# A change to a kernel

A Trainium2 kernel in raw Bass. Each change is traced through the code before it is run; then its result is given, and at the end why.

## The inputs

From the reference program:

~~~python
D_MODEL = 1024
BATCH = 1
SEQ = 512
DEPTH = 2
D_RNN = 1024
RNN_BLOCKS = 16
RNN_BLOCK = D_RNN // RNN_BLOCKS
CONV_WIDTH = 4
LRU_C = 8.0
N_HEADS = 16
QK_NOPE = 64
QK_ROPE = 32
V_HEAD = 64
Q_LORA = 384
KV_LORA = 256
ROPE_THETA = 10000.0
Q_BLOCK = 128
D_MIX = N_HEADS * V_HEAD
IN_WIDTH = 2 * D_RNN + Q_LORA + KV_LORA + QK_ROPE + 2 * D_MIX
D_FF = 3 * D_MODEL
FFN_CONV_WIDTH = 3
ALPHA = (2 * DEPTH) ** 0.25
BETA = (8 * DEPTH) ** -0.25
EPS = 1e-6
NEG_INF = -1e30
HY_WIDTH = D_MODEL // 4
HY_GROUPS = 4
ATT_WIDTH = D_MODEL // 2
ATT_HEADS = 4
ATT_HEAD_DIM = ATT_WIDTH // (2 * ATT_HEADS)
POOL_WINDOWS = (2, 4, 8, 16)
POOL_WIDTH = D_MODEL - HY_WIDTH - ATT_WIDTH
POOL_GROUP = POOL_WIDTH // len(POOL_WINDOWS)
IN_WIDTH_2 = 3 * HY_WIDTH + 3 * ATT_WIDTH + POOL_WIDTH
ROPE_THETA_2 = 500000.0
ROPE_DIM = ATT_HEAD_DIM // 4
HY_EMB = 33
HY_BANDS = (HY_EMB - 1) // 2
HY_FILTER_HIDDEN = 64
HY_DECAY_TARGET = 1e-2
HY_FAST_DECAY = 0.3
HY_SLOW_DECAY = 1.5
HY_SHIFT = 0.0
def setup_inputs(seed=0):
    out = dict(first_inputs(seed))
    for name, value in second_inputs(seed + 1).items():
        if name != "x":
            out[name + "_2"] = value
    return out
def setup_inputs(seed=0):
    import zlib
    import numpy as np
    out = dict(_drawn_inputs(seed))
    spreads = {}
    factors = {'gx_b': 8.0,
     'ga_b': 27.099,
     'q_norm_g': 8.0,
     'kv_norm_g': 8.0,
     'ffn_conv_b': 3.672,
     'hy_conv_b_2': 3.948,
     'hy_fb1_2': 6.194,
     'hy_freq1_2': 5.392,
     'hy_fb2_2': 4.656,
     'hy_freq2_2': 5.101,
     'att_lq1_2': 7.924,
     'att_lk1_2': 5.522,
     'att_lk2_2': 11.13,
     'att_subln_g_2': 3.466,
     'pool_b_2': 7.706,
     'pool_scale_2': 4.454,
     'moe_bgc_2': 7.952,
     'moe_bgf_2': 25.298,
     'ple_bg_2': 26.165,
     'att_lq2_2': 4.401}
    for name, (base, spread) in spreads.items():
        noise = np.random.default_rng([zlib.crc32(name.encode()), seed]).standard_normal(out[name].shape)
        drawn = base * np.exp(spread * noise) if base else spread * noise
        out[name] = jnp.asarray(drawn.astype(out[name].dtype))
    for name, factor in factors.items():
        out[name] = (out[name] * factor).astype(out[name].dtype)
    return out
~~~

## The kernel

This version passes the check below. Parts that the changes do not touch are left out, as marked.

~~~python
from contextlib import ExitStack
import numpy as np
import concourse.bass as bass
from concourse import mybir
F32 = mybir.dt.float32
F32R = mybir.dt.float32r
I32 = mybir.dt.int32
ALU = mybir.AluOpType
ACT = mybir.ActivationFunctionType
AXX = mybir.AxisListType.X
ds = bass.ds
P = 128
S = 512
D = 1024
DEPTH = 2
HEAD = 1
C8 = D // P
# ... lines 18 to 24 left out
EPS1 = 1e-6
PAIRS = HEADS // 2
RAW = 4
SPLIT = 2
# ... lines 29 to 39 left out
DOWN_PER = FC // 8
# ... lines 41 to 52 left out
TWO_PI = 6.283185307179586
# ... lines 54 to 59 left out
    at, out = 0, {}
# ... lines 61 to 67 left out
CST, NCST = columns([("ident", P), ("mask", P), ("invf", 1), ("sign", 1)])
class Count:
    def __init__(self, sem):
        self.sem, self.n, self.off = sem, 0, 0
    def inc(self, ins):
        ins.then_inc(self.sem, 1)
        self.n += 1
    def now(self):
        return self.off + self.n
    def step(self, eng, ins):
        self.inc(ins)
        eng.wait_ge(self.sem, self.now())
    def enter(self, i, per):
        self.base, self.off, self.per = self.n, i * per, per
    def leave(self, times):
        assert self.n == self.base + self.per, (self.n, self.base, self.per)
        self.off, self.n = 0, self.base + self.per * times
# ... lines 85 to 92 left out
    def at(self, name, kb, shape, dt=F32):
        size = int(np.prod(shape[1:])) * 4
        off = self.base + int(kb * 1024)
        assert off + size <= self.end, (name, off + size - self.end)
        return self.nc.alloc_sbuf_tensor_at(name, shape, dt, offset=off)
class Shared:
    def __init__(self, nc, mem, ps):
        self.ps = ps
        self.xh = mem.at("xh", 0, [P, C8, S], F32R)
        self.xl = mem.at("xl", 16, [P, C8, S], F32R)
        self.ring = mem.at("ring", 32, [P, RAW, 8 * P])
        self.wh = mem.at("wh", 48, [P, SPLIT, 8, P], F32R)
        self.wl = mem.at("wl", 56, [P, SPLIT, 8, P], F32R)
        self.z = mem.at("z", 64, [P, C8, S])
        self.par2 = mem.at("par2", 200, [P, NPAR2])
        self.ones_d = mem.at("ones_d", 207.25, [P, P])
        self.eps = mem.at("eps", 207.0625, [P, 4])
# ... lines 110 to 118 stand in the diff
    g.sem_inc(sem["w_turn"], 1)
    raw = sh.ring[:, slot, :]
    hi, lo = (t.rearrange("p a b -> p (a b)") for t in apart or (sh.wh[:, split_slot, :, :], sh.wl[:, split_slot, :, :]))
# ... lines 122 to 134 stand in the diff
        turns = (stop - u) // RAW
        if u % RAW or not turns:
            sp.wait_ge(sem["w_split"], u + 1)
            load_unit(sp, sem, ring, d_w, u % RAW, first + (u + RAW))
            u += 1
            continue
        with sp.Fori(0, turns) as i:
            for j in range(RAW):
                sp.wait_ge(sem["w_split"], i * RAW + (u + j + 1))
                load_unit(sp, sem, ring, d_w, j, i * RAW + (first + u + j + RAW))
        u += turns * RAW
def split_units(g, nc, sem, sh, start, stop):
    def split(n, arrived, slot, split_slot):
        if arrived is not None:
            g.wait_ge(sem[f"w_in{slot}"], arrived)
        g.wait_ge(sem["unit_done"], n + 1)
        split_unit(g, nc, sem, sh, slot, split_slot, n - SPLIT)
    n = start
    while n < stop:
        turns = (stop - n) // RAW
        if n < RAW:
# ... lines 156 to 158 left out
        if n % RAW or not turns:
            split(n, n // RAW * 16, n % RAW, n % SPLIT)
            n += 1
            continue
        with g.Fori(0, turns) as i:
            for j in range(RAW):
                split(i * RAW + (n + j), i * 16 + n // RAW * 16, j, j % SPLIT)
        n += turns * RAW
def split_apart(g, nc, sem, sh, n, apart):
    if n >= RAW:
        g.wait_ge(sem[f"w_in{n % RAW}"], n // RAW * 16)
    split_unit(g, nc, sem, sh, n % RAW, None, n - SPLIT, apart)
def three(nc, out, wh, wl, xh, xl, first, last, **kw):
    nc.tensor.matmul(out, wh, xh, start=first, stop=False, **kw)
    nc.tensor.matmul(out, wh, xl, start=False, stop=False, **kw)
    return nc.tensor.matmul(out, wl, xh, start=False, stop=last, **kw)
def unit_products(pe, nc, sem, sh, xh, xl, bank, n, parity, first=True, last=True, ready=None, order=range(8), apart=None):
    pe.wait_ge(sem["w_split"], n + 1)
    wh, wl = apart or (sh.wh[:, parity, :, :], sh.wl[:, parity, :, :])
    for k in order:
        if ready is not None and k in ready:
            pe.wait_ge(sem[ready[k][0]], ready[k][1])
        mm = three(nc, bank, wh[:, k, :], wl[:, k, :], xh[:, k, :], xl[:, k, :],
                   first and k == order[0], last and k == order[-1])
    mm.then_inc(sem["unit_done"], 1)
def two_units(pe, nc, sem, sh, xh, xl, banks, n, parity, ready, order=tuple(range(C8)), at_first=1):
    pe.wait_ge(sem["w_split"], n + 2)
    for i, k in enumerate(order):
        pe.wait_ge(sem["x_ready"], ready + max(i + 1, at_first))
# ... lines 188 to 194 left out
    def at(name, value):
        return value + layer * per_layer[name]
    return at
def shifted_norm(nc, sem, sh, r, z0, x0, t0, ident, ones_c, ones_d, eps, eps_copy, gain, shift, sqb, sqa, za, tk, of_x):
    ps, z, xh, xl = sh.ps, sh.z, sh.xh, sh.xl
# ... lines 200 to 203 left out
    class Tensor:
        def first_mean(self, pe):
            pe.wait_ge(sem["z_ready"], z0 + 1)
            nc.tensor.matmul(ps_shift, ones_c, z[:, 0, :], start=True, stop=True).then_inc(sem["shift_mm"], 1)
# ... lines 208 to 231 left out
    class Vector:
        def before(self, dve, do, m):
# ... lines 234 to 239 left out
            V.scalar_tensor_tensor(z[:, m, :], xl[:, m, :], ALPHA, ps_res, ALU.mult, ALU.add).then_inc(sem["t_taken"], 1)
# ... lines 241 to 243 left out
        def add(self, dve, do, m, bank):
# ... lines 245 to 250 left out
            if m == 1:
                dve.wait_ge(sem["shift_mm"], r + 1)
                for k in range(2):
                    V.tensor_tensor(z[:, k, :], z[:, k, :], ps_shift, ALU.subtract).then_inc(sem["zs_ready"], 1)
# ... lines 255 to 287 left out
    class Scalar:
        def residual(self, act, m):
            if m:
                act.wait_ge(sem["t_taken"], t0 + m)
            nc.scalar.activation(ps_res, xh[:, m, :], ACT.Copy, scale=ALPHA).then_inc(sem["t_ready"], 1)
        def root_there(self, act):
            nc.scalar.activation(eps_copy, eps, ACT.Sqrt).then_inc(sem["sqrt_there"], 1)
# ... lines 295 to 301 left out
        def root(self, act):
            act.wait_ge(sem["var_ready"], r + 1)
            nc.scalar.activation(std, var, ACT.Sqrt, bias=eps).then_inc(sem["std_there"], 1)
        def normalise(self, act):
            for k in range(C8):
                act.wait_ge(sem["zn_ready"], r * C8 + k + 1)
                nc.scalar.activation(xh[:, k, :], z[:, k, :], ACT.Identity, scale=gain(k), bias=shift(k))
                nc.scalar.activation(z[:, k, :], z[:, k, :], ACT.Identity, scale=gain(k), bias=shift(k)).then_inc(sem["xa_ready"], 1)
    class Pool:
# ... lines 311 to 318 left out
        def low_parts(self, g):
            for k in range(C8):
                g.wait_ge(sem["xa_ready"], x0 + k + 1)
                nc.gpsimd.tensor_tensor(xl[:, k, :], z[:, k, :], xh[:, k, :], ALU.subtract).then_inc(sem["x_ready"], 1)
    return Tensor(), Vector(), Scalar(), Pool()
def entry_sums(nc, sem, sh, r, x0, ident, ones_d, bias, shift_b, eps, sqb, sqa, tk):
    ps, z = sh.ps, sh.z
    ps_bias, ps_sums, ps_sq, ps_sq7, ps_delta = ps[:, 7, 256:256 + C8], ps[:, 1, 0:4 * C8], ps[:, 3, 0:4], ps[:, 2, 0:4], ps[:, 4, :]
    delta, square, var, std, rstd, part = (tk[:, n, :] for n in range(6))
    class Tensor:
        def mean_bias(self, pe):
            nc.tensor.matmul(ps_bias, ones_d, bias, start=True, stop=True).then_inc(sem["bias_mm"], 1)
        def sums(self, pe):
# ... lines 332 to 335 left out
            for k in range(C8):
                pe.wait_ge(sem["xa_ready"], x0 + k + 1)
# ... lines 338 to 364 left out
    class Scalar:
        def rows(self, act, gain, zn):
            def square(k):
                act.wait_ge(sem["xa_ready"], x0 + k + 1)
# ... lines 369 to 371 left out
            for k in range(C8 + 1):
                if k < C8:
                    act.wait_ge(sem["zn_ready"], zn + k + 1)
                    nc.scalar.activation(z[:, k, :], z[:, k, :], ACT.Identity, scale=gain(k), bias=shift_b[:, k:k + 1]
                                         ).then_inc(sem["xa_ready"], 1)
# ... lines 377 to 379 left out
            nc.scalar.activation(std, var, ACT.Sqrt, bias=eps).then_inc(sem["std_there"], 1)
# ... lines 381 to 390 left out
def entry_norm(nc, sem, sh, ident, par, g0, b0, tk):
    ps, z, xh, xl = sh.ps, sh.z, sh.xh, sh.xl
# ... lines 393 to 397 left out
    def vector(dve, do):
# ... lines 399 to 402 left out
        for k in range(C8):
            V.tensor_tensor(z[:, k, :], z[:, k, :], ps_rstd, ALU.mult).then_inc(sem["in_rows"], 1)
            if k + 2 < C8:
                do(V.tensor_tensor(z[:, k + 2, :], z[:, k + 2, :], ps_delta, ALU.subtract))
    def scalar(act):
        for k in range(C8):
            act.wait_ge(sem["in_rows"], k + 1)
            g, b = par[:, g0 + k:g0 + k + 1], par[:, b0 + k:b0 + k + 1]
            nc.scalar.activation(xh[:, k, :], z[:, k, :], ACT.Identity, scale=g, bias=b)
            nc.scalar.activation(z[:, k, :], z[:, k, :], ACT.Identity, scale=g, bias=b).then_inc(sem["xa_ready"], 1)
    def pool(g):
        for k in range(C8):
            g.wait_ge(sem["xa_ready"], k + 1)
            nc.gpsimd.tensor_tensor(xl[:, k, :], z[:, k, :], xh[:, k, :], ALU.subtract).then_inc(sem["x_ready"], 1)
    return tensor, vector, scalar, pool
LN_SEMS = ["z_ready", "sqrt_there", "xa_ready", "x_ready"]
SHIFT_SEMS = ["shift_mm", "zs_ready", "t_ready", "t_taken", "sq_part", "sq_acc", "za_ready", "sum_part", "sum_mm", "sqs_part", "sqs_mm", "delta_ready", "var_ready",
              "std_there", "rstd_there", "delta_mm", "rstd_mm", "zn_ready"]
STREAM_SEMS = [f"w_in{j}" for j in range(RAW)] + ["w_turn", "w_hi", "w_split", "unit_done"]
def reduce_angle(dve, nc, step, r, ang, n):
    step.step(dve, nc.vector.tensor_scalar(n, ang, 1.0 / TWO_PI, MAGIC, ALU.mult, ALU.add))
    step.step(dve, nc.vector.tensor_scalar(n, n, -MAGIC, None, ALU.add))
    step.step(dve, nc.vector.scalar_tensor_tensor(r, n, -PI2_A, ang, ALU.mult, ALU.add))
    step.step(dve, nc.vector.scalar_tensor_tensor(r, n, -PI2_B, r, ALU.mult, ALU.add))
    step.step(dve, nc.vector.scalar_tensor_tensor(r, n, -PI2_C, r, ALU.mult, ALU.add))
    step.step(dve, nc.vector.tensor_scalar(r, r, PI_DOWN, -PI_DOWN, ALU.min, ALU.max))
def first_block(nc, mem, sh, d_x, d_pos, d_cst, d_w, d_gw, d_par, d_par2):
    with ExitStack() as ctx:
        ps, xh, xl = sh.ps, sh.xh, sh.xl
        at = mem.at
# ... lines 433 to 440 left out
        vals = at("vals", 112, [P, 4, D])
# ... lines 442 to 444 left out
        gw = at("gw", 64, [P, PAIRS, 2, P])
        lat_sq = at("lat_sq", 166, [P, KVC + QC, S])
        av = at("av", 128, [P, PAIRS, S])
        m2a = at("m2a", 164, [P, EARLY, S])
        m2b = at("m2b", 188, [P, PAIRS - EARLY, S])
# ... lines 450 to 456 stand in the diff
        tb = at("tb", 164, [P, S])
        tga = at("tga", 194, [P, S])
        stat = at("stat", 192, [P, 2, S])
        osb = at("osb", 192, [P, 4, P])
        tmp = at("tmp", 196, [P, 2, S])
        rope = at("rope", 200, [P, S])
        pars = [at("par_0", 202, [P, NPAR1]), at("par_1", 205.6875, [P, NPAR1])]
        cst, ones_d, eps, par2, tk, apart_next = sh.cst, sh.ones_d, sh.eps, sh.par2, sh.tk, sh.apart
# ... lines 465 to 468 left out
        sqb = at("sqb", 176, [P, 2, S])
        sqa = at("sqa", 180, [P, S])
        za = at("za", 182, [P, S])
        ones_c = at("ones_c", 203.1875, [P, P])
        apart_x = (at("apart_xh", 80, [P, C8, P], F32R)[:, :, :], at("apart_xl", 84, [P, C8, P], F32R)[:, :, :])
# ... lines 474 to 480 stand in the diff
                 "v_mm", "v_ready", "q_mm", "k_mm", "qn_ready", "qr_ready", "k_ready", "s_mm", "nmax_ready", "p_ready",
                 "t_mm", "pt_ready", "o_mm", "o_ready", "y_mm", "y_taken", "merged", "gb_sig", "ga_sig",
                 "ff_tap", "ff_conv", "ff_gelu", "ff_done", "bias_mm"])
        sem, sem_range = sems(nc, ctx, names)
        def chunk(t, k):
# ... lines 486 to 488 left out
        def col(layer, name, k=0):
# ... lines 490 to 510 left out
        ident = cst[:, CST["ident"][0]:CST["ident"][0] + P]
        mask = cst[:, CST["mask"][0]:CST["mask"][0] + P]
        norms = [shifted_norm(nc, sem, sh, 2 * layer + n, (2 * layer + n) * C8, (2 * layer + n) * C8, layer * C8, ident, ones_c[:, :],
                              ones_d[:, :], eps[:, 3:4], eps[:, 2:3],
                              lambda k, layer=layer, n=n: col(layer, f"ln{n + 1}_g", k), lambda k, layer=layer, n=n: col(layer, f"ln{n + 1}_b", k),
                              sqb, sqa[:, :], za[:, :], tk, n == 1) for layer in range(DEPTH) for n in range(2)]
        ln2_b = PAR1["ln2_b"][0]
        entry = entry_sums(nc, sem, sh, 2 * DEPTH, (2 * DEPTH - 1) * C8, ident, ones_d[:, :], pars[DEPTH - 1][:, ln2_b:ln2_b + C8],
                           shift_b[:, :], eps[:, 0:1], sqb, sqa[:, :], tk)
        pos = at("pos", 196, [P, S], I32)
# ... lines 521 to 574 stand in the diff
                    at = counts(layer, PER1)
                    gates_from = U_X // 2
                    if layer:
                        stream_units(sp, sem, sh.ring, d_w, 0, layer * U1, layer * U1 + gates_from)
                        sp.wait_ge(sem["x_ready"], at("x_ready", 0))
                    sp.dma_start(gw[:, :, :, :], d_gw[layer * PAIRS:layer * PAIRS + PAIRS].rearrange("a p (k m) -> p a k m", m=P)
                                 ).then_inc(sem["gw_in"], 16)
                    stream_units(sp, sem, sh.ring, d_w, 0, layer * U1 + (gates_from if layer else 0), layer * U1 + U_DOWN + 3 * DOWN_PER)
                    if layer == DEPTH - 1:
                        sp.wait_ge(sem["shift_mm"], 2 * DEPTH)
                        sp.dma_start(par2[:, :], d_par2[0:1].rearrange("a p n -> p (a n)")).then_inc(sem["par_in"], 16)
                    stream_units(sp, sem, sh.ring, d_w, 0, layer * U1 + U_DOWN + 3 * DOWN_PER, layer * U1 + U1)
                sp.wait_ge(sem["par_in"], 16 * DEPTH + 16)
                for j in range(SPLIT, RAW):
# ... lines 589 to 595 stand in the diff
                        norm = norms[2 * layer + n][3]
                        for m in range(C8 - 1):
                            upto = layer * U1 + first + (m + 1) * per_chunk + SPLIT
                            split_units(g, nc, sem, sh, split, upto)
                            norm.add_squares(g, m)
                            split = upto
                        upto = layer * U1 + first + C8 * per_chunk + SPLIT
                        split_units(g, nc, sem, sh, split, upto)
                        last = layer + n == DEPTH
                        split_apart(g, nc, sem, sh, upto, apart_next if last else apart_x if n else apart_up)
                        if last:
                            entry[3].add_squares(g)
                        else:
                            norm.low_parts(g)
                        split = upto + 1
            @block.tensor
            def _(pe):
                pe.sem_inc(sem["unit_done"], SPLIT)
                for layer in range(DEPTH):
                    at = counts(layer, PER1)
                    def unit(bank, n, parity, xh=sh.xh, xl=sh.xl, **kw):
                        unit_products(pe, nc, sem, sh, xh, xl, bank, at("w_split", n), parity, **kw)
                    if layer:
                        two_units(pe, nc, sem, sh, xh, xl, (ps[:, 0, :], ps[:, 1, :]), layer * U1, 0, at("x_ready", -C8))
# ... lines 620 to 626 stand in the diff
                            mm = nc.tensor.matmul(ps[:, 4, :], ones_d[:, :], lat_sq[:, k, :], start=(k == 0), stop=(k == KVC - 1))
                        mm.then_inc(sem["lat_mm"], 1)
                        for k in range(QC):
                            mm = nc.tensor.matmul(ps[:, 5, :], ones_d[:, :], lat_sq[:, KVC + k, :], start=(k == 0), stop=(k == QC - 1))
                        mm.then_inc(sem["lat_mm"], 1)
# ... lines 632 to 638 left out
                    def values(c):
                        n = U_V + c
                        pe.wait_ge(sem["w_split"], at("w_split", n + 1))
                        for t in range(4):
                            tok = slice(t * P, t * P + P)
# ... lines 644 to 647 left out
                            for k in range(KVC):
                                wh, wl = (w[:, n % 2, 4 * k:4 * k + 4, :].rearrange("p a b -> p (a b)") for w in (sh.wh, sh.wl))
                                mm = three(nc, ps[:, v_bank(t), :], lat_h[:, k, tok], lat_l[:, k, tok], wh, wl,
                                           k == 0, k == KVC - 1)
                            mm.then_inc(sem["unit_done" if t == 3 else "v_mm"], 1)
                    for m in range(C8):
# ... lines 654 to 657 left out
                        unit(ps[:, x_bank(m), :], U_X + m, (U_X + m) % 2)
                        if m == 0:
                            latent_sums()
                        if m == 2:
                            pe.wait_ge(sem["gw_in"], at("gw_in", 16))
# ... lines 663 to 669 left out
                    def project_q(pp, half, bank):
                        n = qk_unit(pp)
                        for c in range(QC):
                            mm = three(nc, ps[:, bank, :], sh.wh[:, n % 2, half * 3 + c, :], sh.wl[:, n % 2, half * 3 + c, :],
# ... lines 674 to 681 left out
                    def half_gate(bank, n, half):
                        if half == 0:
                            pe.wait_ge(sem["w_split"], at("w_split", n + 1))
# ... lines 685 to 725 left out
                    def project_early(p):
                        n = qk_unit(p + 1)
                        pe.wait_ge(sem["w_split"], at("w_split", n + 1))
# ... lines 729 to 742 left out
                    pe.wait_ge(sem["w_split"], at("w_split", U_QK0 + 1))
# ... lines 744 to 790 left out
                    for m in range(C8):
                        if m >= 4:
                            pe.wait_ge(sem["z_ready"], at("z_ready", m - 3))
                        unit(ps[:, m % 4, :], U_OUT + m, m % 2, merged_h, merged_l,
                             ready={C8 - 1: ("merged", at("merged", PAIRS))} if m == 0 else None)
# ... lines 796 to 798 left out
                    def up_tile(i, j, alone=False):
                        pe.wait_ge(sem["ff_conv"], at("ff_conv", i * 4 + j + 1))
                        for half in range(2):
                            unit(ps[:, 2 * j + half, :], i * 8 + (U_UP + 2 * j + half), half, apart=apart_up if alone and not half else None)
                    pe.wait_ge(sem["ff_conv"], at("ff_conv", 1))
                    two_units(pe, nc, sem, sh, xh, xl, (ps[:, 0, :], ps[:, 1, :]), at("w_split", U_UP), U_UP % 2, at("x_ready", 0))
# ... lines 805 to 810 left out
                    for m in range(C8):
                        if m >= 4:
                            pe.wait_ge(sem["z_ready"], at("z_ready", C8 + m - 3))
                        for q in range(DOWN_PER):
                            if m == 0:
                                pe.wait_ge(sem["ff_done"], at("ff_done", HEAD + FC * (q + 1) // DOWN_PER))
                            unit(ps[:, m % 4, :], U_DOWN + m * DOWN_PER + q, (m * DOWN_PER + q) % 2,
                                 hid_h[:, q * 8:q * 8 + 8, :], hid_l[:, q * 8:q * 8 + 8, :],
                                 first=q == 0, last=q == DOWN_PER - 1)
                        if m == 1:
                            norms[2 * layer + 1][0].first_mean(pe)
                            if layer == DEPTH - 1:
                                entry[0].mean_bias(pe)
                    norms[2 * layer + 1][0].sums(pe)
                    if layer == DEPTH - 1:
# ... lines 826 to 831 stand in the diff
                    nc.scalar.activation(lru[:, 1, :], lru[:, 0, :], ACT.Exp, scale=-1.0).then_inc(sem["expl_ready"], 1)
                    for u in range(U_X):
                        act.wait_ge(sem["unit_done"], at("unit_done", SPLIT + u + 1))
                        nc.scalar.activation(lat[:, u, :], ps[:, u % 4, :], ACT.Copy).then_inc(sem["lat_evac"], 1)
                        if u != KVC:
# ... lines 837 to 858 left out
                    for m in range(C8):
# ... lines 860 to 862 left out
                        if m == 0:
                            for n, (bank, width) in enumerate(((4, KVC * P), (5, QC * P))):
                                act.wait_ge(sem["lat_mm"], at("lat_mm", n + 1))
                                nc.scalar.activation(stat[:, n, :], ps[:, bank, :], ACT.Sqrt, scale=float(D) / width,
                                                     bias=eps[:, 3:4]).then_inc(sem["lat_std"], 1)
# ... lines 868 to 888 left out
                    def evac_q(h, bank):
# ... lines 890 to 893 left out
                        nc.scalar.activation(qt[0:64, h % 2, :], ps[0:64, bank, :], ACT.Copy, scale=SCALE1).then_inc(sem["qn_ready"], 1)
                    def evac_k(p):
                        act.wait_ge(sem["k_mm"], at("k_mm", p + 1))
                        nc.scalar.activation(kt[0:64, p % 2, 0, :], ps[0:64, 7, :], ACT.Copy)
                        nc.scalar.activation(kt[0:64, p % 2, 1, :], ps[64:P, 7, :], ACT.Copy).then_inc(sem["k_ready"], 1)
# ... lines 899 to 963 left out
                        entry[2].rows(act, lambda k: col(DEPTH - 1, "ln2_g", k), (2 * DEPTH - 1) * C8)
                    else:
                        norm.normalise(act)
            @block.vector
            def _(dve):
# ... lines 969 to 974 stand in the diff
                    par = pars[layer]
                    def split(v, hi, lo, done):
                        step.step(dve, V.tensor_scalar(hi, v, 1.0, None, ALU.mult))
                        V.tensor_tensor(lo, v, hi, ALU.subtract).then_inc(sem[done], 1)
                    dve.wait_ge(sem["par_in"], 16 * DEPTH)
# ... lines 980 to 1001 left out
                    step.step(dve, V.tensor_tensor(tmp[64:96, 0, :], krope[96:P, :], rope[96:P, :], ALU.mult))
                    step.step(dve, V.tensor_tensor(tmp[64:96, 1, :], krope[64:96, :], rope[64:96, :], ALU.mult))
# ... lines 1004 to 1174 left out
    return sem_range
# ... lines 1176 to 1178 left out
LN_EPS = 1e-5
# ... lines 1180 to 1215 left out
PADW = 8
# ... lines 1217 to 1236 left out
def second_block(nc, mem, sh, sems_before, d_cst, d_tab, d_w, first_unit, d_par, d_p, d_pw, d_rt, d_eu, d_ed, xrows, ypicks, out):
    with ExitStack() as ctx:
        ps, z, xh, xl = sh.ps, sh.z, sh.xh, sh.xl
# ... lines 1240 to 1278 left out
        apart, par, ones_d, eps, tk1 = sh.apart, sh.par2, sh.ones_d, sh.eps, sh.tk
# ... lines 1280 to 1309 left out
        cst = at_("cst2", 204.625, [P, NCST2])
# ... lines 1311 to 1315 left out
        ones_c = at_("ones_c2", 206.25, [P, P])
# ... lines 1317 to 1330 left out
        sem, sem_range = sems(nc, ctx, names)
# ... lines 1332 to 1353 left out
        entry = entry_norm(nc, sem, sh, sh.cst[:, 0:P], par, PAR2["in_g"][0], PAR2["in_b"][0], tk1)
        norms = [shifted_norm(nc, sem, sh, layer, (1 + layer) * C8, (1 + 2 * layer) * C8, layer * C8, ident, ones_c[:, :], ones_d[:, :],
                              eps[:, 0:1], eps[:, 2:3], lambda k: col("ln1_g", k), lambda k: col("ln1_b", k),
                              sqb, sqa[:, :], za[:, :], tk1, False) for layer in range(DEPTH)]
        nc.all_engine_barrier(sems_to_clear=range(min(sem_range.start, sems_before.start), max(sem_range.stop, sems_before.stop)))
        with nc.Block() as block:
            @block.sync
            def _(sp):
                for layer in range(DEPTH):
                    at = counts(layer, PER2)
                    if layer == 0:
                        sp.sem_inc(sem["par_in2"], 16)
# ... lines 1366 to 1378 left out
                    if layer == 0:
                        sp.wait_ge(sem["in_rstd"], 1)
                        sp.dma_start(cst[:, :], d_cst).then_inc(sem["cst_in2"], 16)
                    stream_units(sp, sem, sh.ring, d_w, first_unit, layer * U2, layer * U2 + V_OUT + 2)
                    sp.wait_ge(sem["s_mm2"], at("s_mm2", 4 * AHEADS))
                    load_ple(early_p[:, :, :], early_w[:, :, :].rearrange("p a b -> p (a b)"), 0)
                    stream_units(sp, sem, sh.ring, d_w, first_unit, layer * U2 + V_OUT + 2, layer * U2 + V_PLEG)
# ... lines 1386 to 1393 left out
                    stream_units(sp, sem, sh.ring, d_w, first_unit, layer * U2 + V_PLEG, min(layer * U2 + U2, DEPTH * U2 - RAW))
# ... lines 1395 to 1421 left out
            def _(g):
                step = Count(sem["pool_step"])
                g.sem_inc(sem["w_split"], SPLIT + 1)
                g.sem_inc(sem["w_hi"], 1)
                nc.gpsimd.memset(ones[:, :], 1.0).then_inc(sem["consts"], 1)
                nc.gpsimd.memset(ones_c[:, :], 1.0 / P).then_inc(sem["consts"], 1)
                for layer in range(DEPTH):
# ... lines 1429 to 1432 left out
                    def spectra_product():
# ... lines 1434 to 1438 left out
                        for part, (a, b, op) in enumerate(((kr, ks, ALU.subtract), (ks, kr, ALU.add))):
# ... lines 1440 to 1444 left out
                            G.tensor_tensor(ys_l[:, rows, :], y, ys_h[:, rows, :], ALU.subtract).then_inc(sem["ys_ready"], 1)
# ... lines 1446 to 1505 left out
                    if layer + 1 < DEPTH:
                        g.wait_ge(sem["dn_mm"], at("dn_mm", TILES))
                        split_apart(g, nc, sem, sh, u0 + U2 + SPLIT, apart)
# ... lines 1509 to 1513 left out
                nc.gpsimd.dma_reset(sem_range)
            @block.tensor
            def _(pe):
                pe.sem_inc(sem["unit_done"], SPLIT)
                for layer in range(DEPTH):
                    at = counts(layer, PER2)
                    T = nc.tensor
                    def unit(bank, n, parity, rh=xh, rl=xl, **kw):
                        unit_products(pe, nc, sem, sh, rh, rl, bank, at("w_split", n), parity, **kw)
# ... lines 1523 to 1526 left out
                    two_units(pe, nc, sem, sh, xh, xl, (ps[:, 6, :], ps[:, 7, :]), at("w_split", V_POOL), 0, at("x_ready", 0),
# ... lines 1528 to 1539 left out
                    for n in range(2 * AC):
# ... lines 1541 to 1543 left out
                        if n == 0:
# ... lines 1545 to 1550 left out
                            pe.wait_ge(sem["consts"], 2)
# ... lines 1552 to 1566 left out
                    for q in range(AC):
# ... lines 1568 to 1570 left out
                        pe.wait_ge(sem["w_split"], at("w_split", n + 1))
# ... lines 1572 to 1594 left out
                    def spectra(n):
# ... lines 1596 to 1599 left out
                        if n % 2 == 0:
                            pe.wait_ge(sem["w_split"], at("w_split", u + 1))
# ... lines 1602 to 1609 left out
                    def inverse(q):
# ... lines 1611 to 1614 left out
                        pe.wait_ge(sem["w_split"], at("w_split", n + 1))
# ... lines 1616 to 1622 left out
                    def scores(n):
# ... lines 1624 to 1626 left out
                        for c in range(2):
                            lo = slice(64 * c, 64 * c + 64)
# ... lines 1629 to 1698 left out
                    for m in range(C8):
                        if m >= 4:
                            pe.wait_ge(sem["z_ready"], at("z_ready", C8 + m - 3))
                        unit(ps[:, (m + 2) % 4, :], V_OUT + m, m % 2, mix_h, mix_l,
                             ready=last_ones if m == 0 else None, order=mix_order)
# ... lines 1704 to 1717 left out
                    two_units(pe, nc, sem, sh, xh, xl, (ps[:, 0, :], ps[:, 1, :]), at("w_split", V_PLEG), V_PLEG % 2, at("x_ready", C8))
# ... lines 1719 to 1730 left out
                    pe.wait_ge(sem["xa_ready"], at("xa_ready", 2 * C8))
# ... lines 1732 to 1840 left out
            def _(act):
                for layer in range(DEPTH):
# ... lines 1843 to 1856 left out
                    def filter_sin(n):
                        act.wait_ge(sem["angle"], at("angle", n + 1))
                        A(hid[0:FH, n, :], hid[0:FH, n, :], ACT.Sin).then_inc(sem["sine"], 1)
                    act.wait_ge(sem["pool_zero"], at("pool_zero", 1))
                    for n in range(PC):
                        act.wait_ge(sem["unit_done"], at("unit_done", SPLIT + V_POOL + n + 1))
                        A(pool[:, n, PADW:PADW + S], ps[:, 6 + n, :], ACT.Copy).then_inc(sem["pool_in"], 1)
# ... lines 1864 to 2040 left out
                            A(z[:, k, :], ps[:, k, :], ACT.Identity, scale=g_, bias=b_).then_inc(sem["xa_ready"], 1)
            @block.vector
            def _(dve):
                step = Count(sem["dve_step2"])
                dve.sem_inc(sem["z_ready"], C8)
                for layer in range(DEPTH):
# ... lines 2047 to 2061 left out
                    def angles(n, bank):
# ... lines 2063 to 2078 left out
                    def pooling(n):
# ... lines 2080 to 2082 left out
                        for half in range(2):
# ... lines 2084 to 2088 left out
                            lo = PADW - window // 2
# ... lines 2090 to 2247 left out
                        do(V.tensor_tensor(oh, oh, con_rt("first").unsqueeze(1).to_broadcast([P, 4, 4]), ALU.mult))
# ... lines 2249 to 2423 left out
                            dve.wait_ge(sem["xa_ready"], at("xa_ready", 2 * C8 + i + 1))
# ... lines 2425 to 2430 left out
def build(nc, d, out):
    with ExitStack() as ctx:
        ps = ctx.enter_context(nc.psum_tensor("ps", [P, 8, S], F32))
        mem = Memory(nc)
        sh = Shared(nc, mem, ps)
        sem_range = first_block(nc, mem, sh, d["x"], d["pos"], d["cst"], d["w"], d["gw"], d["par1"], d["par2"])
# ... lines 2437 to 2451 left out
def _first_layout(a):
    out = {}
    w1, gw, par = [], [], []
    for l in range(DEPTH):
        w_in = a["w_in"][l]
# ... lines 2457 to 2494 left out
    cst = np.zeros((P, NCST), np.float32)
# ... lines 2496 to 2508 left out
def _tables():
    t = np.arange(S)
    f = np.arange(S) + 0.5
    ang = 2 * np.pi * np.outer(t, f) / (2 * S)
# ... lines 2513 to 2516 left out
    cst = {}
# ... lines 2518 to 2539 left out
    for g, w in enumerate((2, 4, 8, 16)):
        lo, hi = np.clip(t - w // 2, 0, S - 1), np.clip(t + w // 2 - 1, 0, S - 1)
# ... lines 2542 to 2544 left out
def _second_layout(a):
    out = {}
    dft, idft, cst = _tables()
# ... lines 2548 to 2551 left out
    for l in range(DEPTH):
        w_in = a["w_in_2"][l]
# ... lines 2554 to 2604 left out
def _layout(inputs):
    a = {k: np.asarray(v) for k, v in inputs.items()}
    first, second = _first_layout(a), _second_layout(a)
# ... lines 2608 to 2622 left out
~~~

## The check

Each version is built for the chip and then run in the instruction-level simulator with its race detector on. The run must end, and the outputs must be finite and agree with the reference within bounds. A version can fail by a data race, a semaphore race, a deadlock, NaN or inf, wrong values, a read of memory that it has not written, or a refusal by the build. The simulator fills memory that was never written with NaN and refuses most reads of bytes that still belong to an earlier tile.

## Change 1, to the kernel above

~~~diff
--- before.py
+++ after.py
@@ -110,9 +110,6 @@
         self.tk = mem.at("tk_1", 207.125, [P, 6, 4])
         self.cst = mem.at("cst", 204.625, [P, NCST])
         self.apart = tuple(mem.at(name, kb, [P, C8, P], F32R)[:, :, :] for name, kb in (("apart_h", 116), ("apart_l", 120)))
-def first_units_there(sp, sem):
-    for j in range(SPLIT, RAW):
-        sp.wait_ge(sem[f"w_in{j}"], 16)
 def load_unit(sp, sem, ring, d_w, slot, unit):
     sp.dma_start(ring[:, slot, :], d_w[ds(unit, 1)].rearrange("a p n -> p (a n)")).then_inc(sem[f"w_in{slot}"], 16)
 def split_unit(g, nc, sem, sh, slot, split_slot, n, apart=None):
@@ -122,13 +119,6 @@
     nc.gpsimd.tensor_scalar(hi, raw, 1.0, 0.0, ALU.mult, ALU.add).then_inc(sem["w_hi"], 1)
     g.wait_ge(sem["w_hi"], n + 1)
     nc.gpsimd.tensor_tensor(lo, raw, hi, ALU.subtract).then_inc(sem["w_split"], 1)
-def first_units_in(sp, sem, sh, d_w, first):
-    for j in range(RAW):
-        load_unit(sp, sem, sh.ring, d_w, j, first + j)
-def first_units_split(g, nc, sem, sh):
-    for j in range(SPLIT):
-        g.wait_ge(sem[f"w_in{j}"], 16)
-        split_unit(g, nc, sem, sh, j, j, j)
 def stream_units(sp, sem, ring, d_w, first, start, stop):
     u = start
     while u < stop:
@@ -450,7 +440,7 @@
         tx = at("tx", 88, [P, 2, S])
         ta = at("ta", 92, [P, 2, S])
         lat = at("lat", 176, [P, KVC + 1 + QC, S])
-        angles = at("angles", 176, [P, 4, S])
+        angles = at("angles", 80, [P, 4, S])
         pb = at("pb", 176, [P, 2, 10 * P])
         taps = at("taps", 176, [P, 2, 2, S])
         pt = at("pt", 186, [P, 10 * P])
@@ -474,7 +464,8 @@
         apart_up = (at("apart_uh", 192, [P, C8, P], F32R)[:, :, :], at("apart_ul", 196, [P, C8, P], F32R)[:, :, :])
         kvraw, krope, qraw = lat[:, 0:KVC, :], lat[:, KVC, :], lat[:, KVC + 1:, :]
         names = (STREAM_SEMS + SHIFT_SEMS + ["z_ready", "x_ready", "xa_ready", "sqrt_there",
-                 "gw_in", "par_in", "cst_in", "x_in0", "x_in1", "x_in2", "x_in3",
+                 "gw_in", "par_in", "cst_in", "pos_in", "first_in0", "first_in1", "first_in2", "first_in3", "first_hi0", "first_hi1",
+                 "first_xh", "first_xl", "consts", "x_in0", "x_in1", "x_in2", "x_in3",
                  "lat_evac", "x_tap", "conv_ready", "lat_sq", "lat_mm", "lat_std", "lat_rstd", "lat_ready",
                  "kpe_ready", "dve_step", "ang_ready", "sin_ready", "abs_ready", "expl_ready", "lru_ready", "half_ready",
                  "gate_mm", "gate_sig", "a_ready", "th_ready", "w1_ready", "m2_ready", "mu_ready", "g_ready", "rnn_done",
@@ -521,54 +512,22 @@
         with nc.Block() as block:
             @block.sync
             def _(sp):
-                sp.dma_start(pos[:, :], d_pos).then_inc(sem["par_in"], 16)
+                def load_rows(q):
+                    sp.dma_start(sh.z[:, 2 * q:2 * q + 2, :], d_x[:, 2 * q:2 * q + 2, :]).then_inc(sem[f"x_in{q}"], 16)
+                def load_first(j):
+                    sp.dma_start(sh.ring[:, j, :], d_w[j:j + 1].rearrange("a p n -> p (a n)")).then_inc(sem[f"first_in{j}"], 16)
+                load_rows(0)
+                sp.wait_ge(sem["x_in0"], 16)
+                load_rows(1)
+                load_first(1)
+                sp.wait_ge(sem["x_in1"], 16)
+                load_rows(2)
+                load_rows(3)
+                sp.wait_ge(sem["x_in2"], 16)
+                load_first(2)
                 sp.dma_start(cst[:, :], d_cst).then_inc(sem["cst_in"], 16)
-                for q in range(4):
-                    two = slice(2 * q, 2 * q + 2)
-                    sp.dma_start(sh.z[:, two, :], d_x[:, two, :]).then_inc(sem[f"x_in{q}"], 16)
-                    if q == 1:
-                        first_units_in(sp, sem, sh, d_w, 0)
-                first_units_there(sp, sem)
-            @block.gpsimd
-            def _(g):
-                nc.gpsimd.memset(ones_d[:, :], 1.0 / D)
-                nc.gpsimd.memset(ones_c[:, :], 1.0 / P)
-                nc.gpsimd.memset(eps[:, 3:4], EPS1)
-                nc.gpsimd.memset(eps[:, 0:1], LN_EPS)
-                nc.gpsimd.memset(eps[:, 1:2], 1e-6)
-                first_units_split(g, nc, sem, sh)
-            @block.vector
-            def _(dve):
-                step = Count(sem["dve_step"])
-                fr, sg = CST["invf"][0], CST["sign"][0]
-                dve.wait_ge(sem["par_in"], 16)
-                dve.wait_ge(sem["cst_in"], 16)
-                hi = slice(64, P)
-                ang, n, r = angles[hi, 0, :], angles[hi, 1, :], angles[hi, 2, :]
-                step.step(dve, nc.vector.tensor_copy(ang, pos[hi, :]))
-                step.step(dve, nc.vector.tensor_scalar(ang, ang, cst[hi, fr:fr + 1], None, ALU.mult))
-                reduce_angle(dve, nc, step, r, ang, n)
-                c = angles[64:96, 2, :]
-                step.step(dve, nc.vector.tensor_scalar(angles[64:96, 3, :], c, -1.0, None, ALU.mult))
-                step.step(dve, nc.vector.tensor_tensor(c, c, angles[64:96, 3, :], ALU.max))
-                nc.vector.tensor_scalar(c, c, -1.0, TWO_PI / 4, ALU.mult, ALU.add).then_inc(sem["ang_ready"], 1)
-                for k in range(C8):
-                    dve.wait_ge(sem["xa_ready"], k + 1)
-                    nc.vector.tensor_tensor(xl[:, k, :], sh.z[:, k, :], xh[:, k, :], ALU.subtract)
-                dve.wait_ge(sem["sin_ready"], 1)
-                nc.vector.tensor_scalar(rope[hi, :], rope[hi, :], cst[hi, sg:sg + 1], None, ALU.mult)
-            @block.scalar
-            def _(act):
-                for k in range(C8):
-                    act.wait_ge(sem[f"x_in{k // 2}"], 16)
-                    nc.scalar.activation(xh[:, k, :], sh.z[:, k, :], ACT.Copy).then_inc(sem["xa_ready"], 1)
-                    if k == 3:
-                        act.wait_ge(sem["ang_ready"], 1)
-                        nc.scalar.activation(rope[64:P, :], angles[64:P, 2, :], ACT.Sin).then_inc(sem["sin_ready"], 1)
-        nc.all_engine_barrier(sems_to_clear=sem_range)
-        with nc.Block() as block:
-            @block.sync
-            def _(sp):
+                sp.dma_start(pos[:, :], d_pos).then_inc(sem["pos_in"], 16)
+                load_first(3)
                 for layer in range(DEPTH):
                     sp.dma_start(pars[layer][:, :], d_par[layer:layer + 1].rearrange("a p n -> p (a n)")).then_inc(sem["par_in"], 16)
                 for layer in range(DEPTH):
@@ -589,7 +548,19 @@
                     sp.wait_ge(sem[f"w_in{j}"], DEPTH * U1 // RAW * 16)
             @block.gpsimd
             def _(g):
-                g.sem_inc(sem["w_split"], SPLIT)
+                nc.gpsimd.memset(ones_d[:, :], 1.0 / D).then_inc(sem["consts"], 1)
+                nc.gpsimd.memset(ones_c[:, :], 1.0 / P).then_inc(sem["consts"], 1)
+                nc.gpsimd.memset(eps[:, 3:4], EPS1).then_inc(sem["consts"], 1)
+                nc.gpsimd.memset(eps[:, 0:1], LN_EPS).then_inc(sem["consts"], 1)
+                nc.gpsimd.memset(eps[:, 1:2], 1e-6).then_inc(sem["consts"], 1)
+                raw, hi, lo = sh.ring[:, 1, :], *(t[:, 1, :, :].rearrange("p a b -> p (a b)") for t in (sh.wh, sh.wl))
+                g.wait_ge(sem["first_in1"], 16)
+                nc.gpsimd.tensor_scalar(hi, raw, 1.0, 0.0, ALU.mult, ALU.add).then_inc(sem["first_hi1"], 1)
+                g.wait_ge(sem["first_hi1"], 1)
+                g.wait_ge(sem["w_split"], 1)
+                nc.gpsimd.tensor_tensor(lo, raw, hi, ALU.subtract).then_inc(sem["w_split"], 1)
+                for j in range(SPLIT, RAW):
+                    g.wait_ge(sem[f"first_in{j}"], 16)
                 split = SPLIT
                 for layer in range(DEPTH):
                     for n, (first, per_chunk) in enumerate(((U_OUT, 1), (U_DOWN, DOWN_PER))):
@@ -620,7 +591,10 @@
                     for u in range(2 if layer else 0, U_X):
                         if u >= 4:
                             pe.wait_ge(sem["lat_evac"], at("lat_evac", u - 3))
-                        unit(ps[:, u % 4, :], u, u % 2, apart=apart_x if layer and u == 2 else None)
+                        unit(ps[:, u % 4, :], u, u % 2, apart=apart_x if layer and u == 2 else None,
+                             ready=None if layer or u else {k: ("first_xl", k + 1) for k in range(C8)})
+                    pe.wait_ge(sem["consts"], 5)
+                    pe.wait_ge(sem["cst_in"], 16)
                     def latent_sums():
                         pe.wait_ge(sem["lat_sq"], at("lat_sq", KVC + QC))
                         for k in range(KVC):
@@ -826,6 +800,15 @@
                         entry[0].sums(pe)
             @block.scalar
             def _(act):
+                act.dma_start(sh.ring[:, 0, :], d_w[0:1].rearrange("a p n -> p (a n)")).then_inc(sem["first_in0"], 16)
+                act.wait_ge(sem["first_in0"], 16)
+                nc.scalar.activation(sh.wh[:, 0, :, :].rearrange("p a b -> p (a b)"), sh.ring[:, 0, :], ACT.Copy).then_inc(sem["first_hi0"], 1)
+                for k in range(C8):
+                    act.wait_ge(sem[f"x_in{k // 2}"], 16)
+                    nc.scalar.activation(xh[:, k, :], sh.z[:, k, :], ACT.Copy).then_inc(sem["first_xh"], 1)
+                act.wait_ge(sem["ang_ready"], 1)
+                nc.scalar.activation(rope[64:P, :], angles[64:P, 2, :], ACT.Sin).then_inc(sem["sin_ready"], 1)
+                act.wait_ge(sem["consts"], 5)
                 for layer in range(DEPTH):
                     at = counts(layer, PER1)
                     act.wait_ge(sem["abs_ready"], at("abs_ready", 1))
@@ -969,6 +952,26 @@
                 step = Count(sem["dve_step"])
                 dve.sem_inc(sem["ff_conv"], 4)
                 dve.sem_inc(sem["ff_done"], HEAD)
+                dve.wait_ge(sem["first_hi0"], 1)
+                nc.vector.tensor_tensor(sh.wl[:, 0, :, :].rearrange("p a b -> p (a b)"), sh.ring[:, 0, :],
+                                        sh.wh[:, 0, :, :].rearrange("p a b -> p (a b)"), ALU.subtract).then_inc(sem["w_split"], 1)
+                for k in range(C8):
+                    dve.wait_ge(sem["first_xh"], k + 1)
+                    nc.vector.tensor_tensor(xl[:, k, :], sh.z[:, k, :], xh[:, k, :], ALU.subtract).then_inc(sem["first_xl"], 1)
+                fr, sg = CST["invf"][0], CST["sign"][0]
+                dve.wait_ge(sem["pos_in"], 16)
+                dve.wait_ge(sem["cst_in"], 16)
+                upper = slice(64, P)
+                ang, n, r = angles[upper, 0, :], angles[upper, 1, :], angles[upper, 2, :]
+                step.step(dve, nc.vector.tensor_copy(ang, pos[upper, :]))
+                step.step(dve, nc.vector.tensor_scalar(ang, ang, cst[upper, fr:fr + 1], None, ALU.mult))
+                reduce_angle(dve, nc, step, r, ang, n)
+                c = angles[64:96, 2, :]
+                step.step(dve, nc.vector.tensor_scalar(angles[64:96, 3, :], c, -1.0, None, ALU.mult))
+                step.step(dve, nc.vector.tensor_tensor(c, c, angles[64:96, 3, :], ALU.max))
+                nc.vector.tensor_scalar(c, c, -1.0, TWO_PI / 4, ALU.mult, ALU.add).then_inc(sem["ang_ready"], 1)
+                dve.wait_ge(sem["sin_ready"], 1)
+                step.step(dve, nc.vector.tensor_scalar(rope[upper, :], rope[upper, :], cst[upper, sg:sg + 1], None, ALU.mult))
                 for layer in range(DEPTH):
                     at = counts(layer, PER1)
                     V = nc.vector
~~~

### Trace

1. The diff, hunk by hunk.
- `first_units_there`, `first_units_in` and `first_units_split` go; they touched `ring`, `wh`, `wl`, `w_in*`, `w_hi`, `w_split`.
- `angles` moves from KB 176 to KB 80 (8 KiB).
- Ten semaphore names are added: `pos_in`, `first_in0..3`, `first_hi0/1`, `first_xh`, `first_xl`, `consts`.
- The prologue Block and the `all_engine_barrier(sems_to_clear=sem_range)` after it go. SP now loads x, units 1 to 3, `cst` and `pos` in the main Block.
- Pool: five memsets on `consts`, the split of unit 1, waits on `first_in2` and `first_in3`; the `w_split` preset goes.
- PE: unit 0 waits on `first_xl`; then waits on `consts` and `cst_in`.
- ACT: loads unit 0, writes `wh[:,0]`, the eight `xh` and the Sin.
- DVE: writes `wl[:,0]`, the eight `xl`, the angles and the sign multiply.

2. Is the `w_split` count still right? The old preset was 2. Now DVE increments once for unit 0, and Pool executes `g.wait_ge(sem["w_split"], 1)` before its own increment for unit 1. The values 1 and 2 therefore have one author each, in a fixed order. PE's unit 0 waits for 1 and unit 1 waits for 2. Unit 2 on Pool waits for `unit_done` >= 3, which is the preset 2 plus unit 0, then makes `w_split` 3. Its `n - SPLIT` is 0, so it waits for `w_hi` >= 1; unit 1 used `first_hi1`, so `w_hi` starts at 0 as needed. Closed.

3. Do the ring slots and `w_in` counts agree? The first loads use `first_in*`, so `w_in0` is 0 until unit 4 arrives. `split(n, n // RAW * 16, ...)` for n = 4 waits for 16, and a middle unit n = 8 waits for 32. The last wait, `DEPTH * U1 // RAW * 16`, still counts only streamed units. `stream_units` at u = 0 waits for `w_split` >= 1 before overwriting slot 0. DVE's subtraction read that slot, and ACT's read precedes it through `first_hi0`. Slot 1 waits for 2, which is Pool's own completion. Slots 2 and 3 are read by Pool only after `first_in2` and `first_in3`. Closed.

4. Can unit 0 on PE read x too early? `ready` gives k = 0 a wait of `first_xl` >= 1, k = 4 a wait of 5 and k = 7 a wait of 8. DVE waits for `first_xh` >= k+1 before each subtraction, so `xh[k]` is complete as well. The stationary operand `wh[:,0]` from ACT is ordered by `first_hi0` and then `w_split`. Closed by `pe.wait_ge(sem[ready[k][0]], ready[k][1])`.

5. Are constants and angles ordered? `pos_in` and `cst_in` precede the DVE reads, each angle operation is stepped, `ang_ready` precedes Sin, and `sin_ready` precedes the multiply. `angles` spans KB 80 to 88, directly above `z` (64 to 80) and below `tx` (88). `lat` at 176 no longer shares its bytes. PE and ACT both wait for `consts` >= 5. `par_in` now receives only the two parameter loads, so the wait for `16 * DEPTH` is exact. The first later use of KB 80 to 88 may be in left-out lines; nothing is concluded about it.

6. Can the start block itself? ACT's wait on `ang_ready` comes after all eight `first_xh` increments, and DVE's angles need those plus two DMAs that wait on nothing from DVE. SP waits only on `x_in0`, `x_in1` and `x_in2`, its own DMAs. Pool needs `w_split` >= 1 from DVE, which needs only ACT's unit 0 copy. No cycle.

7. What did the removed barrier separate? Its last readers of `z` were ACT's `activation(xh[:, k, :], sh.z[:, k, :], ...)` and DVE's `tensor_tensor(xl[:, k, :], sh.z[:, k, :], ...)`. `z` is `mem.at("z", 64, [P, C8, S])`: 2048 bytes per k, so k = 0..3 occupy KB 64 to 72 and k = 4..7 occupy KB 72 to 80. `gw = at("gw", 64, [P, PAIRS, 2, P])`, with 16 heads and `PAIRS = HEADS // 2` = 8, is 8 * 2 * 128 * 4 = 8192 bytes, KB 64 to 72. The two tensors share the bytes of k = 0..3 exactly.

8. Who orders the `gw` load after those reads? SP in layer 0 runs `load_first(3)`, the two `pars` loads, then enters the layer loop. There `if layer:` skips `sp.wait_ge(sem["x_ready"], at("x_ready", 0))`, and the next statement is `sp.dma_start(gw[:, :, :, :], ...)`. SP's earlier waits are `x_in0`, `x_in1` and `x_in2`. Those mean that x rows 0 to 5 have landed, so they order the two DMA writes of KB 64 to 72. They say nothing about ACT or DVE having read them. No wait on `first_xh`, `first_xl` or `w_split` stands before the `gw` DMA; the first is inside the following `stream_units`.

9. Could another chain give the order? The DMA writes `gw` as soon as SP issues it and waits on no semaphore of its own; the Trainium skill's DMA page says any such wait happens on the issuing sequencer before dispatch. For k = 3, DVE reads z after `first_xh` >= 4, which ACT raises after `x_in1`. SP passes that same `x_in1` independently. After that point the two paths meet nowhere before the `gw` write. PE's `gw_in` wait protects readers of `gw` from being early, not readers of `z` from being late. In the earlier version the all-engine barrier supplied the edge.

10. Is the second use of the `gw` region affected? In layer 1 the `x_ready` wait stands before the load, and its lines are unchanged. The fault is confined to layer 0. If the write lands early, `xh` or `xl` for k up to 3 takes gate weights, which would also give wrong values.

11. Ranking. The weight stream, x readiness, constants and start order all close. The unordered pair is the SP write of `gw` at KB 64 to 72 against the ACT and DVE reads of `z[:, 0:4, :]`. It exists on every schedule and is met in the first microseconds, before any output could be compared. The forecast is a data race reported on `z`/`gw`; wrong values would be its consequence only if the detector let it by.

Verdict before the run: it fails with a data race (chance of passing: 5 in 100).

### Result

The version failed with a data race.

~~~text
RaceCondition: Single-core race (core 0)
WRITE(gw_74) without proper synchronization with prior op READ(z_54) which is DVE instruction #2, but this WRITE is only synchronized with DVE instructions through #0. The current op is SDMA packets on HWDGE queue of SP (qSPDynamicHW) engines 0,1,2,3,4,5,6,7,8,9,10,11,12,13,14,15 (#11 on engine 0).
Prior Instruction I-9242 : DVE TensorTensor wait:S[first_xh]>=1 out=[dt.float32r@xl_50_set:[[4096, 128], [1, 512]]] in=[dt.float32@z_54_set:[[4096, 128], [1, 512]], dt.float32r@xh_49_set:[[4096, 128], [1, 512]]] op=AluOpType.subtract  update:S[first_xl]++1
Current Instruction I-124 :  SP DMACopy out=[dt.float32@gw_74_set:[[2048, 128], [256, 8], [1, 256]]] in=[dt.float32@in_gw_set:[[256, 128], [32768, 8], [1, 256]]] queue=qSPDynamicHW mode=Copy oob_is_err=True cce_op=AluOpType.bypass single_packet=False ant_dge_precooked=True  update:S[gw_in]+=16
~~~

## Trying a fix

Steps 7 to 9 found it: WRITE(gw_74) is SP's layer-0 load, READ(z_54) is DVE's `first_xl` subtraction after `first_xh` >= 1. SP must wait until `z[:, 0:4, :]` is read; `first_xl` >= 4 covers DVE directly and ACT through `first_xh`.

~~~diff
--- before.py
+++ after.py
@@ -537,4 +537,6 @@
                         stream_units(sp, sem, sh.ring, d_w, 0, layer * U1, layer * U1 + gates_from)
                         sp.wait_ge(sem["x_ready"], at("x_ready", 0))
+                    else:
+                        sp.wait_ge(sem["first_xl"], 4)
                     sp.dma_start(gw[:, :, :, :], d_gw[layer * PAIRS:layer * PAIRS + PAIRS].rearrange("a p (k m) -> p a k m", m=P)
                                  ).then_inc(sem["gw_in"], 16)
~~~

DVE's fourth subtraction completes only after ACT's fourth copy, so both readers of KB 64 to 72 are ordered before `gw`. Only DVE raises `first_xl`, so later increments cannot confuse the count. The four increments need unit 0 and x loads already issued, so no cycle arises. The main risk is another overlap formerly separated by the barrier, at KB 72 to 80 or 80 to 88, whose first users are likely in left-out lines. Chance of passing: 82 in 100.

The patched version passed the check.

The run confirms that the wait for four `first_xl` increments cures the reported race, and that no overlap at KB 72 to 88 trips the check; the patched version was not run on a chip. It gives up issuing the `gw` load, and the SP weight loads behind it, before those reads end. Units up to `gates_from` could be streamed ahead of the wait, as layer 1 does; that is untested.

## Why change 1 failed

The deciding rule comes from the Trainium skill's overview page: engines run in parallel and order only through semaphores, and unsynchronised access to the same memory is a real hazard. A buffer may be overwritten only after its last readers have finished, and the arrival of their data does not prove that. Before the change, `nc.all_engine_barrier(sems_to_clear=sem_range)` protected these lines. A chip could put gate weights into `xh` or `xl`; this was not run.

The trace in hindsight. The forecast was right. Steps 7 and 8 decided it. The message confirms PAIRS of 8, whose `HEADS` line is left out, through its `[256, 8]` pattern.

Step 5 is false in "`par_in` now receives only the two parameter loads": the `par2` load also increments it, which makes three loads and 48 in all. That load comes after the `shift_mm` wait, and DVE's early wait for 32 still needs both earlier loads. Its "each angle operation is stepped" does not hold for the last one, which increments `ang_ready` instead; ACT's wait on that semaphore orders the Sin after it.

Step 5 left open the later users of KB 80 to 88. The patched version keeps `angles` there, and the check found no fault in it. The closings of steps 2, 3, 4 and 6 agree with that pass.

To carry over. When a barrier between two blocks is removed, list each buffer placed on bytes that the first block reads or writes, and find what orders its first conflicting access in the second block after those accesses have completed, directly or through a chain of waits. A wait on the arrival of the old data alone does not cover its readers, and a wait under `if layer:` does not cover layer 0.
